# A change to a kernel

A Trainium2 kernel in Tile for eight cores. Each change is traced through the code before it is run; then its result is given, and at the end why.

## The inputs

From the reference program:

~~~python
D_MODEL = 1024
BATCH = 1
SEQ = 512
DEPTH = 2
GRID_W = 64
CTX_LEN = 256
HEAD_DIM = 64
ATTN_W = D_MODEL // 2
N_Q_HEADS = ATTN_W // HEAD_DIM
N_KV_HEADS = max(1, N_Q_HEADS // 4)
GQA_GROUP = N_Q_HEADS // N_KV_HEADS
KV_W = N_KV_HEADS * HEAD_DIM
ROPE_AXIS_DIM = HEAD_DIM // 2
ROPE_THETA = 10000.0
Q_BLOCK = 128
FOURIER_W = D_MODEL // 4
FOURIER_GROUPS = 4
FOURIER_GROUP_DIM = FOURIER_W // FOURIER_GROUPS
HYENA_W = D_MODEL - ATTN_W - FOURIER_W
HYENA_BANDS = 16
HYENA_EMB = 1 + 2 * HYENA_BANDS
HYENA_FILTER_W = 64
HYENA_FAST_DECAY = 0.3
HYENA_SLOW_DECAY = 1.5
HYENA_TARGET = 1e-2
MIX_W = ATTN_W + FOURIER_W + HYENA_W
Q0 = 0
K0 = ATTN_W
V0 = K0 + KV_W
F0 = V0 + KV_W
H0 = F0 + FOURIER_W
IN_W = H0 + 3 * HYENA_W
D_FF = int(math.ceil(8 * D_MODEL / 3 / 128)) * 128
NORM_EPS = 1e-6
kernel_name = 'hybrid_attn_fourier_hyena_dit'
~~~

The reference program's inputs, by name, type and shape, before any split over the cores:

~~~text
x: bfloat16 [1, 512, 1024]
c: bfloat16 [1, 1024]
ctx: bfloat16 [1, 256, 1024]
c_ctx: bfloat16 [1024]
w_mod: bfloat16 [2, 1024, 6144]
b_mod: bfloat16 [2, 6144]
g_pre_mix: bfloat16 [2, 1024]
g_post_mix: bfloat16 [2, 1024]
g_pre_ffn: bfloat16 [2, 1024]
g_post_ffn: bfloat16 [2, 1024]
w_in: bfloat16 [2, 1024, 1792]
g_q: bfloat16 [2, 64]
g_k: bfloat16 [2, 64]
w_fourier: bfloat16 [2, 256, 256]
w_hy_conv: bfloat16 [2, 3, 768]
b_hy_conv: bfloat16 [2, 768]
hy_w1: bfloat16 [2, 33, 64]
hy_b1: bfloat16 [2, 64]
hy_fr1: bfloat16 [2, 64]
hy_w2: bfloat16 [2, 64, 64]
hy_b2: bfloat16 [2, 64]
hy_fr2: bfloat16 [2, 64]
hy_w3: bfloat16 [2, 64, 512]
hy_bias: bfloat16 [2, 256]
w_out: bfloat16 [2, 1024, 1024]
w_up: bfloat16 [2, 1024, 5632]
w_ffn_conv: bfloat16 [2, 3, 5632]
b_ffn_conv: bfloat16 [2, 5632]
w_down: bfloat16 [2, 2816, 1024]
~~~

## The kernel

This version passes the check below. Parts that the changes do not touch are left out, as marked.

~~~python
import math
import ml_dtypes
import numpy as np
from concourse import bass, mybir
F32 = mybir.dt.float32
F16 = mybir.dt.float16
BF16 = mybir.dt.bfloat16
AF = mybir.ActivationFunctionType
OP = mybir.AluOpType
AX = mybir.AxisListType
GROUPS = [list(range(8))]
EPS = 1e-6
def input_shard_spec():
    return {}
def make_constants():
    L = 512
    n = np.arange(L, dtype=np.float64)
    fa = 2 * np.pi * np.outer(n, n + 0.5) / 1024.0
    fd = np.stack([np.cos(fa), -np.sin(fa)], axis=1).reshape(4, 128, 2, L).transpose(1, 0, 2, 3)
    odd = 2 * np.pi * np.outer(n + 0.5, n + 0.5) / 1024.0
    sc = np.stack([np.cos(odd), np.sin(odd)], axis=1)
    sc = sc.reshape(4, 128, 2, L).transpose(1, 0, 2, 3)
    ev = 2 * np.pi * (np.outer(n, n) % L) / L
    cs = np.stack([np.cos(ev), np.sin(ev)], axis=1)
    cs = cs.reshape(4, 128, 2, L).transpose(1, 0, 2, 3)
    c64 = 2 * np.pi * (np.outer(np.arange(64), np.arange(64)) % 64) / 64.0
    ch = np.concatenate([np.cos(c64), -np.sin(c64)], axis=0) / 8.0
    ch = np.stack([ch[:, 0:32], ch[:, 32:64]], axis=0)
    f32 = np.float32
    zs, decays = [], []
    deltas = np.abs(np.linspace(math.log(1e-2) / 1.5, math.log(1e-2) / 0.3, 256, dtype=f32))
    for ln in (512, 256):
        t = np.linspace(0.0, 1.0, ln, dtype=f32)[:, None]
        bands = np.linspace(1e-4, 15, 16, dtype=f32)
        ang = (f32(2.0 * math.pi) * np.arange(ln, dtype=f32)[:, None] / f32(ln) * bands[None, :]).astype(f32)
        zs.append(np.concatenate([t, np.cos(ang), -np.sin(ang)], axis=-1).T)
        dec = np.exp(-t * deltas[None, :]).astype(f32)
        both = np.stack([dec, dec], axis=1)
        both[0, 1, :] = 0.0
        decays.append(both)
    z = np.concatenate(zs, axis=1).astype(f32)
    zh = z.astype(np.float16)
    z = np.concatenate([zh, (z - zh.astype(f32)).astype(np.float16)], axis=0)
    dec = np.concatenate(decays, axis=0).reshape(6, 128, 2, 8, 32).transpose(3, 1, 0, 2, 4)
    dec = np.ascontiguousarray(dec).astype(f32)
    inv = 10000.0 ** (-np.arange(0, 32, 2, dtype=np.float64) / 32)
    pos = np.arange(512)
    ar = np.outer(pos // 64, inv)
    ac = np.outer(pos % 64, inv)
    cos = np.concatenate([np.cos(ar), np.cos(ar), np.cos(ac), np.cos(ac)], axis=1)
    sin = np.concatenate([-np.sin(ar), np.sin(ar), -np.sin(ac), np.sin(ac)], axis=1)
    cos = np.concatenate([cos, np.ones((256, 64))], axis=0)
    sin = np.concatenate([sin, np.zeros((256, 64))], axis=0)
    rope = np.stack([cos, sin], axis=0).reshape(2, 6, 128, 64).transpose(2, 0, 1, 3)
    c = np.ascontiguousarray
    return dict(
        sc=c(sc).astype(np.float16),
        cs=c(cs).astype(np.float16),
        ch=c(ch).astype(np.float16),
        z=c(z),
        dec=dec,
        rope=c(rope).astype(np.float16),
        fd=c(fd).astype(np.float16),
        ident=np.eye(128, dtype=f32).astype(ml_dtypes.bfloat16),
    )
def kernel(tc, ins, outs):
    nc = tc.nc
    out = outs[0]
    pid = nc.partition_id()
    const = {k: nc.inline_tensor(v, name="k_" + k) for k, v in make_constants().items()}
    ds = bass.ds
    V, S, P, T, D = nc.vector, nc.scalar, nc.gpsimd, nc.tensor, nc.sync
    with (
        tc.sbuf_pool(name="cst", bufs=1) as cst,
        tc.sbuf_pool(name="wts", bufs=1) as wts,
        tc.sbuf_pool(name="act", bufs=1) as act,
        tc.sbuf_pool(name="wrk", bufs=2) as wrk,
        tc.psum_pool(name="ps", bufs=1) as ps,
    ):
        def mm(name, dtype=F32):
            return ps.tile([128, 512 if dtype == F32 else 1024], dtype, tag="mm", bufs=4, name=name)
        def big(name):
            return ps.tile([128, 1024], F32, tag="big", bufs=2, name=name)
        def warm(n):
            pw = mm("p_warm")
            for _ in range(n):
                T.matmul(pw[:], ones16[:], zeros[:], start=True, stop=True)
        def half(name):
            return ps.tile([128, 512], F32, tag="big", bufs=2, name=name)
        hold = [None]
        box = {}
        def after(token):
            hold[0] = token
        def behind(token, inst):
            if token is not None:
                tc.add_manual_dep(
                    inst.ins,
                    token.ins.name,
                    mybir.DependencyInfo(mybir.DependencyClass.Sync, mybir.DependencyReason.DATA),
                    reason="behind an arrival",
                )
        loaded = [None]
        def load(out, in_, eng=None):
            inst = (eng or D).dma_start(out=out, in_=in_)
            if hold[0] is not None:
                tc.add_manual_dep(
                    inst.ins,
                    hold[0].ins.name,
                    mybir.DependencyInfo(mybir.DependencyClass.Sync, mybir.DependencyReason.DATA),
                    reason="loads leave the queues to the exchange",
                )
            loaded[0] = inst
        def load_wmod(l, c0, c1, tag, bufs):
            w = wts.tile([128, 2048 if tag == "wf" else 8192], BF16, tag=tag, bufs=bufs, name="wmod")
            return w[:, 0 : c1 - c0], ins["w_mod"][l, ds(pid * 128, 128), c0:c1]
        def load_win(l):
            wa = wts.tile([128, 8, 256], BF16, tag="wa", bufs=1, name="wa")
            wh = wts.tile([128, 8, 96], BF16, tag="wh", bufs=1, name="wh")
            return wa, wh
        def start_win(l, w, part=(0, 1)):
            wa, wh = w
            src = ins["w_in"][l, :, :].rearrange("(k p) n -> p k n", p=128)
            if 0 in part:
                load(out=wa[:, :, 0:64], in_=src[:, :, ds(pid * 64, 64)])
                load(out=wa[:, :, 64:128], in_=src[:, :, ds((pid // 4) * 64 + 512, 64)])
                load(out=wa[:, :, 128:192], in_=src[:, :, ds((pid // 4) * 64 + 640, 64)])
                load(out=wa[:, :, 192:256], in_=src[:, :, ds((pid // 2) * 64 + 768, 64)])
            if 1 in part:
                for n in range(3):
                    load(out=wh[:, :, 32 * n : 32 * n + 32], in_=src[:, :, ds(pid * 32 + 1024 + 256 * n, 32)])
        idb = cst.tile([128, 128], BF16, name="idb")
        r0 = cst.tile([2, 128], BF16, name="r0")
        rm = cst.tile([96, 128], BF16, name="rm")
        ra = cst.tile([16, 128], BF16, name="ra")
        rb = cst.tile([48, 128], BF16, name="rb")
        rhy = cst.tile([4, 128], BF16, name="rhy")
        xob = act.tile([96, 1024], BF16, name="xob")
        wma, wma_src = load_wmod(0, 0, 2048, "wf", 1)
        first = cst.tile([1, 2], F32, name="first")
        P.memset(first[:], 0.0)
        startup = tc.manual_schedule(
            engines={
                mybir.EngineType.DVE,
                mybir.EngineType.Activation,
                mybir.EngineType.PE,
                mybir.EngineType.Pool,
            }
        )
        startup.__enter__()
        S.activation(first[:, 0:1], first[:, 1:2], AF.Silu)
        zt = act.tile([66, 768], F16, name="zt", tag="sq", bufs=1)
        w1b = cst.tile([66, 2, 64], BF16, name="w1b")
        load(out=zt[:], in_=const["z"][:, :], eng=P)
        for h in range(2):
            load(out=w1b[33 * h : 33 * h + 33], in_=ins["hy_w1"][:, :, :].rearrange("l e f -> e l f"), eng=P)
        for n, name in enumerate(("hy_b1", "hy_fr1", "hy_b2", "hy_fr2")):
            load(out=rhy[n : n + 1, :], in_=ins[name][:, :].rearrange("l f -> (l f)").unsqueeze(0), eng=P)
        load(out=idb[:], in_=const["ident"][:, :])
        load(out=r0[0:1, :], in_=ins["c"][0:1, ds(pid * 128, 128)], eng=S)
        load(out=r0[1:2, :], in_=ins["c_ctx"][ds(pid * 128, 128)].unsqueeze(0), eng=S)
        load(out=wma, in_=wma_src)
        load(out=xob[0:64, :], in_=ins["x"][0, ds(pid * 64, 64), :])
        load(out=xob[64:96, :], in_=ins["ctx"][0, ds(pid * 32, 32), :])
        csl = cst.tile([128, 2], F16, name="csl")
        p = mm("p_r0", BF16)
        T.transpose(p[:, 0:2], r0[:], idb[0:2, 0:2])
        S.activation(csl[:], p[:, 0:2], AF.Silu)
        load(out=rm[:], in_=ins["b_mod"][:, :].rearrange("l (s p) -> (l s) p", p=128))
        load(out=ra[:], in_=ins["g_pre_mix"][:, :].rearrange("l (j p) -> (l j) p", p=128))
        w_in = [load_win(0), None]
        HY = 0
        w2d = cst.tile([128, 128], BF16, name="w2d")
        V.memset(w2d[:], 0.0)
        for l in range(2):
            load(out=w2d[64 * l : 64 * l + 64, 64 * l : 64 * l + 64], in_=ins["hy_w2"][l, :, :])
        w3b = cst.tile([128, 2, 32], BF16, name="w3b")
        dec = cst.tile([128, 6, 2, 32], F32, name="dec")
        hyb = cst.tile([128, 2, 32], BF16, name="hyb")
        sc = cst.tile([128, 4, 2, 512], F16, name="sc")
        rope = cst.tile([128, 2, 6, 64], F16, name="rope")
        gqk = cst.tile([128, 2, 2, 64], BF16, name="gqk")
        rh = cst.tile([8, 96], BF16, name="rh")
        cs = cst.tile([128, 4, 2, 512], F16, name="cs")
        fd = wts.tile([128, 4, 2, 512], F16, tag="wu", bufs=1, name="fd")
        ch = cst.tile([128, 32], F16, name="ch")
        rf = cst.tile([16, 352], BF16, name="rf")
        ident = cst.tile([128, 128], F32, name="ident")
        V.tensor_copy(ident[:], idb[:])
        id16 = cst.tile([128, 128], F16, name="id16")
        V.tensor_copy(id16[:], idb[:])
        mhalf = cst.tile([128, 16], F32, name="mhalf")
        V.memset(mhalf[:], -0.5)
        ones16 = cst.tile([128, 128], F16, name="ones16")
        V.memset(ones16[:], 1.0)
        zeros = cst.tile([128, 512], F16, name="zeros")
        V.memset(zeros[:], 0.0)
        eps = cst.tile([128, 1], F32, name="eps")
        V.memset(eps[:], EPS)
        onesb = cst.tile([128, 128], BF16, name="onesb")
        V.memset(onesb[:], 1.0)
        ones32 = cst.tile([96, 128], F32, name="ones32")
        V.memset(ones32[:], 1.0)
        def modulate_start(parts, every, meanwhile=lambda: None):
            p, cols, mine = modulate_mm(parts)
            return modulate_send(parts, every, cols, mine, meanwhile)
        def modulate_mm(parts):
            p = mm("p_mod")
            cols = sum(w.shape[1] // 128 for _, _, w in parts)
            mine = cst.tile([128, 2 * cols], F32, name=f"mine{cols}")
            c0 = 0
            for _, _, w in parts:
                for n in range(w.shape[1] // 128):
                    T.matmul(
# ... lines 214 to 217 left out
            return p, cols, mine
        def modulate_send(parts, every, cols, mine, meanwhile=lambda: None):
            ef = every[:, :, 0 : 2 * cols]
            with tc.collective(replica_groups=GROUPS, shared_outs=[ef], sems=1) as cc:
                (recv,) = cc.sems
                inc = cc.remote_dma_broadcast_einops(ef, mine[:], remote_sem=recv, repeat="R p f -> S p R f")
                meanwhile()
                box["token"] = cc.wait_inc(recv, inc, acquire=[ef])
            return parts, cols, ef
        def modulate_finish(state):
            parts, cols, ef = state
            res = cst.tile([128, cols, 2], F32, name=f"res{cols}")
            V.tensor_reduce(res[:].rearrange("p c v -> p (c v)"), ef.rearrange("p r f -> p f r"), AX.X, OP.add)
            c0 = 0
            where = {}
            for l, s0, w in parts:
                n = w.shape[1] // 128
                for k in range(n // 8):
# ... lines 236 to 240 left out
        def pre_gain(mod, l, s_sh, gain):
            g = cst.tile([128, 8, 2], F32, name="gsc", tag="gsc", bufs=4)
            gb = gain.unsqueeze(2).to_broadcast([128, 8, 2])
            V.scalar_tensor_tensor(g[:], mod[l, s_sh + 1], 1.0, gb, OP.add, OP.mult)
            return g, mod[l, s_sh]
        def post_gain(mod, l, s, gain):
            g = cst.tile([128, 8, 2], F32, name="gpo", tag="gpo", bufs=4)
            V.tensor_tensor(g[:], mod[l, s], gain.unsqueeze(2).to_broadcast([128, 8, 2]), OP.mult)
            return g
        xc = act.tile([128, 8, 96], F32, name="xc")
        gt = act.tile([128, 3, 8, 96], F16, name="gt")
        P.memset(gt[96:128, 2, :, :], 0.0)
        ssx = cst.tile([128, 96], F32, name="ssx")
        def over_j(ap, nj=8):
            return ap.unsqueeze(1).to_broadcast([128, nj, ap.shape[-1]])
        def side(ap, v, w):
            return ap[:, :, v : v + 1].to_broadcast([128, ap.shape[1], w])
        def col_sum(p1, col, sq, ntk, js=range(8), first=True, last=True):
            for j in js:
                T.matmul(
                    p1[0:ntk, col : col + 1], sq[:, j, 0:ntk], onesb[:, 0:1], start=first and j == js[0], stop=last and j == js[-1]
                )
        def rsqrt(src, ntk, name):
            r = wrk.tile([96, 1], F32, name="r", tag=name)
            box["first"] = V.tensor_scalar(r[0:ntk], src, 1.0 / 1024, EPS, OP.mult, OP.add)
            P.tensor_tensor(r[0:ntk], r[0:ntk], mhalf[0:ntk, 0:1], OP.pow)
            return r
        def spread(r, ntk, name):
            dg = wrk.tile([96, 96], F32, name="dg", tag="dg", bufs=1)
            V.tensor_scalar_mul(dg[0:ntk, 0:ntk], ident[0:ntk, 0:ntk], r[0:ntk])
            p2 = mm(name)
            T.matmul(p2[:, 0:ntk], ones32[0:ntk, :], dg[0:ntk, 0:ntk], start=True, stop=True)
            return p2
        NJ = 6
        def exchange(ox, oc, meanwhile=lambda: None):
            hx = act.tile([128, 8, 512], F16, tag="hx", bufs=1, name="hx")
            hc = act.tile([128, 8, 256], F16, tag="hc", bufs=1, name="hc")
            sends = [(hx[:, 0:4], ox[:, 0:4]), (hx[:, 4:8], ox[:, 4:8])]
            if oc is not None:
                sends.append((hc[:], oc[:]))
            with tc.collective(replica_groups=GROUPS, shared_outs=[d for d, _ in sends], sems=len(sends)) as cc:
                incs = [
                    cc.remote_dma_broadcast_einops(
                        d.rearrange("p j (r t) -> p j r t", r=8), o, remote_sem=sem, repeat="R p j t -> S p j R t"
                    )
                    for (d, o), sem in zip(sends, cc.sems)
                ]
                meanwhile()
                for (d, _), sem, inc in zip(sends, cc.sems, incs):
                    box["token"] = cc.wait_inc(sem, inc, acquire=[d])
            return hx, hc
        def gained(pre, ntk):
            g = pre[0]
            xg = act.tile([128, 8, 96], F32, name="xg", tag="xg", bufs=1)
            P.tensor_tensor(xg[:, :, 0:64], xc[:, :, 0:64], side(g, 0, 64), OP.mult)
            if ntk == 96:
                P.tensor_tensor(xg[:, :, 64:96], xc[:, :, 64:96], side(g, 1, 32), OP.mult)
            return xg
        SPLIT = ((0, 5), (5, 8))
        def all_sum(p, sq, ntk, js=range(8), first=True, last=True):
            for j in js:
                T.matmul(p[:, 0:ntk], onesb[:], sq[:, j, 0:ntk], start=first and j == js[0], stop=last and j == js[-1])
        def norm_factor(src, ntk, name):
            r = wrk.tile([128, 96], F32, name="r", tag=name, bufs=1)
            S.activation(r[:, 0:ntk], src, AF.Abs_reciprocal_sqrt, bias=eps[:], scale=1.0 / 1024)
            return r
        def advance(halves, ga, pre, ntk, xg=None, dst=None, table=AF.Silu, meanwhile=lambda: None):
            with tc.manual_schedule(
                engines={mybir.EngineType.DVE, mybir.EngineType.Pool, mybir.EngineType.Activation, mybir.EngineType.PE}
            ):
                return advance_body(halves, ga, pre, ntk, xg, dst, table, meanwhile)
        def advance_body(halves, ga, pre, ntk, xg, dst, table, meanwhile):
            sq = act.tile([128, 8, 96], BF16, name="sqn", tag="sqn")
            m2 = act.tile([128, 8, 96], BF16, name="m2n", tag="m2", bufs=1)
            xm = act.tile([128, 8, 96], BF16, name="xmn", tag="qn", bufs=1)
            m = act.tile([128, 8, 96], F32, name="mres", tag="mres")
            p1 = mm("p_st")
            for a, (j0, j1) in enumerate(SPLIT):
# ... lines 319 to 323 left out
                if ntk == 96:
                    V.tensor_tensor(m[:, js, 64:96], pv[:, :, 64:96], side(ga[:, js], 1, 32), OP.mult)
            if dst is not None:
                r1 = norm_factor(p1[:, 0:ntk], ntk, "rs1")
                for js in (slice(0, 4), slice(4, 8)):
# ... lines 329 to 343 left out
            mg = act.tile([128, 8, 96], F32, name="mg", tag="m1", bufs=1)
# ... lines 345 to 348 left out
            t = wrk.tile([128, 96], F32, name="t", tag="tss", bufs=1)
# ... lines 350 to 359 left out
            ox = act.tile([128, 8, 64], F16, name="ox", tag="ox", bufs=1)
# ... lines 361 to 367 left out
            if ntk == 96:
                oc = act.tile([128, 8, 32], F16, name="oc", tag="oc", bufs=1)
# ... lines 370 to 377 left out
            if table is not None:
                touch = cst.tile([1, 1], F32, name="touch", tag="touch", bufs=1)
# ... lines 380 to 383 left out
        def filter_hidden():
            rcb = cst.tile([128, 4], F32, name="rcy")
# ... lines 386 to 388 left out
            fsc = cst.tile([128, 2], F32, name="fsc")
# ... lines 390 to 392 left out
            fsb = cst.tile([128, 2], F32, name="fsb")
# ... lines 394 to 397 left out
            h1 = act.tile([128, 768], F16, name="h1", tag="qn", bufs=1)
            h2 = wrk.tile([128, 768], F16, name="h2", tag="pr")
            w1s = w1b[:].rearrange("e l f -> e (l f)")
            pairs = ((w1s, zt, h1), (w2d[:], h1, h2))
            def hidden_stage(stage):
# ... lines 403 to 406 left out
                t = act.tile([128, 768], F32, name="ft", tag="m1", bufs=1)
                k = act.tile([128, 768], F32, name="fk", tag="m2", bufs=1)
# ... lines 409 to 411 left out
                def last(eng=V):
                    eng.tensor_scalar(k[:], t[:], magic, magic, OP.add, OP.subtract)
                    eng.tensor_tensor(t[:], t[:], k[:], OP.subtract)
                    S.activation(dst[:], t[:], AF.Sin, scale=6.283185)
                return last
            return h2, hidden_stage
        def filter_taps(h2):
            pm = wrk.tile([128, 4, 3, 2, 32], F16, name="pm", tag="ptt")
            snorm = cst.tile([128, 3, 32], F32, name="snorm")
            abs_ = []
            def case_taps(case):
# ... lines 423 to 432 left out
                hd = wrk.tile([128, 4, 2, 32], F32, name="hd", tag="hd", bufs=3)
# ... lines 434 to 439 left out
                ab = wrk.tile([128, 4, 2, 32], F16, name="ab", tag="ab", bufs=3)
# ... lines 441 to 459 left out
        def filter_spectra(pm):
            kr = cst.tile([128, 4, 3, 32], F32, name="kr")
            ki = cst.tile([128, 4, 3, 32], F32, name="ki")
# ... lines 463 to 477 left out
        def spectra_scaled(snorm, kr, ki, pfs):
            sb = snorm[:].rearrange("p a c -> p (a c)").unsqueeze(1).to_broadcast([128, 4, 96])
            for k, pf in zip((kr, ki), pfs):
                V.tensor_tensor(
                    k[:].rearrange("p j a c -> p j (a c)"), pf[:, 0:384].rearrange("p (j f) -> p j f", j=4), sb, OP.mult
                )
            hyb32 = cst.tile([128, 2, 32], F32, name="hyb32")
            P.tensor_scalar(hyb32[:], hyb[:], 1.0 / 32.0, None, OP.mult)
            for case, l in enumerate((0, 1, 0)):
                P.tensor_tensor(
                    kr[:, :, case, :], kr[:, :, case, :], hyb32[:, l, :].unsqueeze(1).to_broadcast([128, 4, 32]), OP.add
                )
        def rope_tables(l, token=None):
            cg = cst.tile([128, 6, 2, 64], F32, name="cg", tag="cg", bufs=1)
            sg = cst.tile([128, 6, 2, 64], F32, name="sg", tag="sg", bufs=1)
# ... lines 493 to 506 left out
        every = act.tile([128, 8, 96], F32, name="everya", tag="gr", bufs=1)
        sq0 = act.tile([128, 8, 96], BF16, name="sqn", tag="sqn")
        ssq0 = cst.tile([96, 1], F32, name="ssq0")
        junk = act.tile([96, 1024], F16, name="junk", tag="qkt", bufs=1)
        rmc = cst.tile([128, 96], F32, name="rmc")
        rca = cst.tile([128, 16], F32, name="rca")
        xg = act.tile([128, 8, 96], F32, name="xg", tag="xg", bufs=1)
        def first_norm():
# ... lines 515 to 522 left out
            xn = act.tile([96, 1024], F16, name="xn", tag="cx", bufs=1)
# ... lines 524 to 539 left out
        load(
            out=dec[:].rearrange("p t h c -> p (t h c)"),
            in_=const["dec"][ds(pid, 1), :, :, :, :].rearrange("o p t h c -> p (o t h c)"),
        )
        w3src = ins["hy_w3"][:, :, :].rearrange("l e f -> (l e) f")
        load(out=w3b[:, 0, :], in_=w3src[:, ds(pid * 32, 32)])
        load(out=w3b[:, 1, :], in_=w3src[:, ds(pid * 32 + 256, 32)])
        load(out=rope[:], in_=const["rope"][:, :, :, :])
        for q, name in enumerate(("g_q", "g_k")):
            load(out=gqk[:, :, q, :], in_=ins[name][:, :].partition_broadcast(128))
        load(out=rh[0:6, :].rearrange("a (g c) -> a g c", g=3), in_=ins["w_hy_conv"][:, :, :].rearrange("l t (g c) -> (l t) g c", g=3)[:, :, ds(pid * 32, 32)])
        load(out=rh[6:8, :].rearrange("a (g c) -> a g c", g=3), in_=ins["b_hy_conv"][:, :].rearrange("l (g c) -> l g c", g=3)[:, :, ds(pid * 32, 32)])
        hold[0] = None
        mod = modulate_finish(mod)
        g0, sh0 = pre_gain(mod, 0, 0, rca[:, 0:8])
        ox = act.tile([128, 8, 64], F16, name="ox", tag="ox", bufs=1)
        oc = act.tile([128, 8, 32], F16, name="oc", tag="oc", bufs=1)
# ... lines 557 to 570 left out
        def first_squares():
            S.activation(sq0[:], xc[:], AF.Square)
            p2 = mm("p_st")
            all_sum(p2, sq0, 96)
            S.copy(ssx[:], p2[:, 0:96])
        warm(8)
        def all_taps():
            taps, case_taps = filter_taps(box["h2"])
            for case in range(3):
                case_taps(case)
            box["taps"] = taps
        startup.__exit__(None, None, None)
        def load_wout(l):
            wo = wts.tile([128, 8, 1024], BF16, tag="wo", bufs=1, name="wo")
            wf = wts.tile([128, 2, 1024], BF16, tag="wf", bufs=1, name="wf")
            return wo, wf
        def start_wf(l, w):
            wo, wf = w
            load(out=wf[:], in_=ins["w_out"][l, 512:768, :].rearrange("(t p) n -> p t n", p=128))
        def start_wout(l, w):
            wo, wf = w
            load(out=wo[0:64, :, :], in_=ins["w_out"][l, 0:512, :].rearrange("(s p) n -> p s n", p=64))
            load(out=wo[96:128, :, 0:256], in_=ins["w_fourier"][l, :, :].rearrange("(r k) n -> k r n", k=32))
            load(out=wo[64:96, :, :], in_=ins["w_out"][l, 768:1024, :].rearrange("(s p) n -> p s n", p=32))
        def load_wup(l):
            return wts.tile([128, 8, 2, 352], BF16, tag="wu", bufs=1, name="wu")
        def start_wup(l, wu):
            src = ins["w_up"][l, :, :].rearrange("(k p) n -> p k n", p=128)
            for gv in range(2):
                load(out=wu[:, :, gv, :], in_=src[:, :, ds(pid * 352 + gv * 2816, 352)])
        def load_wdown(l, i, part=(0, 8), wd=None):
            m = 128 if i < 2 else 96
            if wd is None:
                wd = wts.tile([128, 8, 1024], BF16, tag="wd", bufs=3, name="wd")
            rows = ins["w_down"][l, :, :].rearrange("(r q) n -> q r n", q=352)
            rs = slice(*part)
            load(out=wd[0:m, rs, :], in_=rows[128 * i : 128 * i + m, rs, :])
            return wd
        after(box["token"])
        start_win(0, w_in[0], (1,))
        load(out=ch[:], in_=const["ch"][ds(pid % 2, 1), :, :].rearrange("o p c -> p (o c)"))
        load(out=hyb[:], in_=ins["hy_bias"][:, ds(pid * 32, 32)].partition_broadcast(128))
        w_out = [load_wout(0), None]
        load(out=fd[:], in_=const["fd"][:, :, :, :])
        load(out=sc[:], in_=const["sc"][:, :, :, :])
        start_wf(0, w_out[0])
        load(out=cs[:], in_=const["cs"][:, :, :, :])
        wmb, wmb_src = load_wmod(0, 2048, 6144, "wd", 3)
# ... lines 619 to 621 left out
        for gv in range(2):
            load(
                out=rf[6 * gv : 6 * gv + 6, :],
                in_=ins["w_ffn_conv"][:, :, ds(pid * 352 + gv * 2816, 352)].rearrange("l t c -> (l t) c"),
            )
            load(out=rf[12 + 2 * gv : 14 + 2 * gv, :], in_=ins["b_ffn_conv"][:, ds(pid * 352 + gv * 2816, 352)])
        wmb1, wmb1_src = load_wmod(1, 0, 6144, "wd", 3)
        load(out=wmb1, in_=wmb1_src)
        start_wout(0, w_out[0])
        w_up = [load_wup(0), None]
        w_down = [[load_wdown(0, 0, (0, 4))], []]
        def alltoall(dst, src):
            with tc.collective(replica_groups=GROUPS, shared_outs=[dst], sems=1) as cc:
                (recv,) = cc.sems
                inc = cc.remote_dma_broadcast_einops(dst, src, remote_sem=recv, rearrange="R p S f -> S p R f")
                box["token"] = cc.wait_inc(recv, inc, acquire=[dst])
        def mixer(*args):
            with tc.manual_schedule(
                engines={mybir.EngineType.PE, mybir.EngineType.DVE, mybir.EngineType.Activation, mybir.EngineType.Pool}
            ):
                return mixer_body(*args)
        def mixer_body(l, hx, hc, cg, sg):
# ... lines 644 to 646 left out
            mix = act.tile([128, 8, ntk], F16, name="mix", tag="mix", bufs=1)
            def tok(t, j):
                if t < 4:
                    return hx[:, j, 128 * t : 128 * t + 128]
                return hc[:, j, 128 * (t - 4) : 128 * (t - 3)]
            vf = act.tile([128, 6, 128], F16, name="vf", tag="vf", bufs=1)
            qk = act.tile([128, 6, 2, 64], F16, name="qk", tag="qk", bufs=1)
            live = {}
            def project(b):
# ... lines 656 to 672 left out
                sq = wrk.tile([128, 2, nq, 64], F32, name="sq", tag="sqq")
                S.activation(sq[:], pv[:, :, c0:128].rearrange("p u (q d) -> p u q d", d=64), AF.Square)
                S.copy(vf[:, bs, 0 : c1 - 128], pv[:, :, 128:c1])
                ssq = wrk.tile([128, 2 * nq], F32, name="ssq", tag="ssq")
# ... lines 677 to 679 left out
            def rotate(b):
# ... lines 681 to 683 left out
                m1 = wrk.tile([128, 2, nq, 64], F32, name="m1", tag="m1q")
                m2 = wrk.tile([128, 2, nq, 64], F32, name="m2", tag="m2q")
# ... lines 686 to 693 left out
            def scale(b):
                ssq, q0, nq, m1 = live.pop(b)
                V.tensor_tensor(
                    qk[:, 2 * b : 2 * b + 2, q0:2, :],
                    m1[:],
                    ssq[:].rearrange("p (t q) -> p t q", q=nq).unsqueeze(3).to_broadcast([128, 2, nq, 64]),
                    OP.mult,
                )
            cx = act.tile([96, 512], F32, name="cx", tag="cx", bufs=1)
            cc_ = act.tile([96, 256], F32, name="cc_", tag="cc_", bufs=1)
            u16 = act.tile([32, 768], F16, name="u16", tag="u16", bufs=1)
            phs = {}
            HW = ((cx, 512, 0, hx), (cc_, 256, 512, hc))
            def hyena_in(w):
                dst, n, off, src = HW[w]
                ph = mm("p_h")
                for j in range(8):
                    T.matmul(ph[0:96, 0:n], wh[:, j, :], src[:, j, :], start=j == 0, stop=j == 7)
                phs[w] = ph
                S.activation(dst[:], ph[0:96, 0:n], AF.Identity, bias=hw[3], scale=hw[1])
            def hyena_conv(w, part):
                dst, n, off, src = HW[w]
                pt = phs[w][0:96, 0:n]
                if part == 0:
                    V.scalar_tensor_tensor(dst[:, 1:n], pt[:, 0 : n - 1], hw[0], dst[:, 1:n], OP.mult, OP.add)
                else:
                    V.scalar_tensor_tensor(dst[:, 0 : n - 1], pt[:, 1:n], hw[2], dst[:, 0 : n - 1], OP.mult, OP.add)
            def hyena_gate(w):
                dst, n, off, src = HW[w]
                V.tensor_tensor(u16[:, off : off + n], dst[32:64, :], dst[64:96, :], OP.mult)
            qkt = act.tile([64, 2, 768], F16, name="qkt", tag="qkt", bufs=1)
            def heads_x():
                for q in (1, 0):
                    pt = mm("p_qkt", F16)
                    for t in range(4):
                        T.transpose(pt[0:64, 128 * t : 128 * t + 128], qk[:, t, q, :], id16[:])
                    if q == 1:
                        V.tensor_copy(qkt[:, q, 0:512], pt[0:64, 0:512])
                    else:
                        S.copy(qkt[:, q, 0:512], pt[0:64, 0:512])
            def heads_ctx():
                pt = mm("p_qkc", F16)
                q0 = l
                for q in range(q0, 2):
                    for t in range(2):
                        T.transpose(pt[0:64, 256 * q + 128 * t : 256 * q + 128 * t + 128], qk[:, 4 + t, q, :], id16[:])
                V.tensor_copy(
                    qkt[:, q0:2, 512:768], pt[0:64, 256 * q0 : 512].rearrange("p (q t) -> p q t", t=256)
                )
            o16 = act.tile([128, 6, 64], F16, name="o16", tag="o16", bufs=1)
            def scores(t):
# ... lines 745 to 752 left out
                mx = wrk.tile([128, 1], F32, name="mx", tag="mx", bufs=3)
                V.reduce_max(mx[:], pss[:, 0:wid], axis=AX.X)
                V.tensor_scalar_mul(mx[:], mx[:], -0.125)
                pr = wrk.tile([128, 768], F16, name="pr", tag="pr")
                sm = wrk.tile([128, 1], F32, name="sm", tag="sm", bufs=3)
                S.activation(pr[:, 0:wid], pss[:, 0:wid], AF.Exp, bias=mx[:], scale=0.125, accum_out=sm[:])
                live[t] = pr, sm
            def flip(t, eng):
                pr, sm = live[t]
                n = 6 if t < 4 else 2
                ppt = mm("p_pt", F16)
                for i in range(n):
                    T.transpose(ppt[:, 128 * i : 128 * i + 128], pr[:, 128 * i : 128 * i + 128], id16[:])
                ptt = wrk.tile([128, 768], F16, name="ptt", tag="ptt")
                if eng is V:
                    V.tensor_copy(ptt[:, 0 : 128 * n], ppt[:, 0 : 128 * n])
                else:
                    S.copy(ptt[:, 0 : 128 * n], ppt[:, 0 : 128 * n])
                live[t] = ptt, sm
            def weigh(t):
                ptt, sm = live.pop(t)
                chunks = range(6) if t < 4 else range(4, 6)
                V.reciprocal(sm[:], sm[:])
                po = mm("p_o")
                for n, c in enumerate(chunks):
                    T.matmul(
                        po[:, 0:64], ptt[:, 128 * n : 128 * n + 128], vf[:, c, 0:64], start=n == 0, stop=n == len(chunks) - 1
                    )
                V.tensor_scalar_mul(o16[:, t, :], po[:, 0:64], sm[:])
            def attn_out(w):
                t0, ntl = ((0, 4), (4, 2))[w]
                lo, hi = ((0, 64), (64, 96))[w]
                pt = mm("p_ot", F16)
                for t in range(ntl):
                    T.transpose(pt[0:64, 128 * t : 128 * t + 128], o16[:, t0 + t, :], id16[:])
                V.tensor_copy(mix[0:64, :, lo:hi], pt[0:64, 0 : 128 * ntl].rearrange("p (r t) -> p r t", r=8))
            ut = act.tile([128, 4, 2, 32], F16, name="ut", tag="ut", bufs=1)
            def hyena_turn():
                pu = mm("p_ut", F16)
                for t in range(6 if l == 0 else 4):
                    T.transpose(pu[:, 32 * t : 32 * t + 32], u16[:, 128 * t : 128 * t + 128], id16[0:32, 0:32])
                V.tensor_copy(ut[:, :, 0, :], pu[:, 0:128].rearrange("p (t c) -> p t c", c=32))
                if l == 0:
                    V.tensor_copy(ut[:, 0:2, 1, :], pu[:, 128:192].rearrange("p (t c) -> p t c", c=32))
# ... lines 797 to 811 left out
            def hyena_middle(pd):
                kr, ki, _ = box["spectra"]
                ab = act.tile([128, 4, 2, 2, 32], F16, name="yab", tag="yab", bufs=1)
                t1 = act.tile([128, 4, 2, 2, 32], F32, name="t1", tag="m1", bufs=1)
                t2 = act.tile([128, 4, 2, 2, 32], F32, name="t2", tag="m2", bufs=1)
# ... lines 817 to 851 left out
            gg = act.tile([128, 768], F16, name="gg", tag="gg", bufs=1)
            def fourier_in(w):
                n = (512, 256)[w]
                t0, ntl = ((0, 4), (4, 2))[w]
                pg = mm("p_g")
                for q in range(2):
                    for t in range(ntl):
                        rhs = cs[:, t, q, :] if w == 0 else cs[:, t, q, 0:512:2]
                        T.matmul(pg[64 * q : 64 * q + 64, 0:n], vf[:, t0 + t, 64:128], rhs, start=t == 0, stop=t == ntl - 1)
                S.activation(gg[:, 512 * w : 512 * w + n], pg[:, 0:n], AF.Copy, scale=1.0 / math.sqrt(n))
            def fourier_out(w):
                n = (512, 256)[w]
                pq = mm("p_fy")
                T.matmul(pq[96:128, 0:n], ch[:], gg[:, 512 * w : 512 * w + n], start=True, stop=True)
                lo, hi = ((0, 64), (64, 96))[w]
                S.copy(mix[96:128, :, lo:hi], pq[96:128, 0:n].rearrange("p (r t) -> p r t", r=8))
            touch = cst.tile([1, 1], F32, name="touch", tag="touch", bufs=1)
            if l == 0:
# ... lines 870 to 872 left out
                rch = cst.tile([96, 8], F32, name="rch")
# ... lines 874 to 981 left out
            rec = act.tile([128, 8, ntk], F16, name="mixr", tag="mixr", bufs=1)
# ... lines 983 to 988 left out
            warm(3 if l == 0 else 7)
            wo, wf = w_out[l]
            pf = mm("p_ff")
            for t in range(2):
                for r in range(8):
                    T.matmul(
                        pf[:, ntk * t : ntk * t + ntk],
                        wo[96:128, r, 128 * t : 128 * t + 128],
                        rec[96:128, r, :],
                        start=r == 0,
                        stop=r == 7,
                    )
            ff = act.tile([128, 2, ntk], F16, name="ff", tag="u16", bufs=1)
            S.copy(ff[:].rearrange("p t n -> p (t n)"), pf[:, 0 : 2 * ntk])
            pb = [half("p_mix"), half("p_mix")]
            for a, (j0, j1) in enumerate(SPLIT):
                for j in range(j0, j1):
                    for r in range(8):
                        T.matmul(
                            pb[a][:, ntk * (j - j0) : ntk * (j - j0 + 1)],
                            wo[0:96, r, 128 * j : 128 * j + 128],
                            rec[0:96, r, :],
                            start=j == j0 and r == 0,
                            stop=False,
                        )
                for j in range(j0, j1):
                    for t in range(2):
                        T.matmul(
                            pb[a][:, ntk * (j - j0) : ntk * (j - j0 + 1)],
                            wf[:, t, 128 * j : 128 * j + 128],
                            ff[:, t, :],
                            start=False,
                            stop=j == j1 - 1 and t == 1,
                        )
            return pb
        def ffn(*args):
            with tc.manual_schedule(
                engines={mybir.EngineType.PE, mybir.EngineType.DVE, mybir.EngineType.Activation, mybir.EngineType.Pool}
            ):
                return ffn_body(*args)
        def ffn_body(l, hx, hc, fill):
            wu, wd = w_up[l], w_down[l]
            ntk = 96 if l == 0 else 64
            fcn = [0]
            rec = act.tile([128, 3, 8, ntk], F16, name="gr", tag="gr", bufs=1)
            pb = [half("p_dn"), half("p_dn")]
            def up(i):
                m = 128 if i < 2 else 96
                for n, lo, hi, src in ((512, 0, 64, hx), (256, 64, 96, hc))[: 2 if l == 0 else 1]:
                    cv = []
                    pus = [mm("p_u"), mm("p_u")]
                    for j0, j1 in ((0, 4), (4, 8)) if i == 0 and lo == 0 else ((0, 8),):
                        for gv in range(2):
                            for j in range(j0, j1):
                                T.matmul(
                                    pus[gv][0:m, 0:n],
                                    wu[:, j, gv, 128 * i : 128 * i + m],
                                    src[:, j, :],
                                    start=j == 0,
                                    stop=j == 7,
                                )
                    for gv in range(2):
                        c = act.tile([128, 512], F32, name="fc", tag=("qn", "m1", "m2", "sq")[fcn[0] % 4], bufs=1)
                        fcn[0] += 1
                        k0 = 6 * gv + 3 * l
                        kb = 12 + 2 * gv + l
                        S.activation(
                            c[0:m, 0:n],
                            pus[gv][0:m, 0:n],
                            AF.Identity,
                            bias=rcf[0:m, i, kb : kb + 1],
                            scale=rcf[0:m, i, k0 + 1 : k0 + 2],
                        )
                        cv.append(c)
                    for gv in range(2):
                        k0 = 6 * gv + 3 * l
                        c = cv[gv][0:m, 0:n]
                        pu = pus[gv][0:m, 0:n]
                        w0, w2 = rcf[0:m, i, k0 : k0 + 1], rcf[0:m, i, k0 + 2 : k0 + 3]
                        V.scalar_tensor_tensor(c[:, 1:n], pu[:, 0 : n - 1], w0, c[:, 1:n], OP.mult, OP.add)
                        V.scalar_tensor_tensor(c[:, 0 : n - 1], pu[:, 1:n], w2, c[:, 0 : n - 1], OP.mult, OP.add)
                        if gv == 0:
                            S.activation(c, c, AF.Silu)
                    V.tensor_tensor(
                        gt[0:m, i, :, lo:hi],
                        cv[0][0:m, 0:n].rearrange("p (r t) -> p r t", r=8),
                        cv[1][0:m, 0:n].rearrange("p (r t) -> p r t", r=8),
                        OP.mult,
                    )
            def down(i):
                m = 128 if i < 2 else 96
                for j in range(8):
                    a = int(j >= SPLIT[1][0])
                    o = ntk * (j - SPLIT[a][0])
                    for r in range(8):
                        T.matmul(
                            pb[a][:, o : o + ntk],
                            wd[i][0:m, r, 128 * j : 128 * j + 128],
                            rec[0:m, i, r, :],
                            start=i == 0 and r == 0 and j == SPLIT[a][0],
                            stop=i == 2 and r == 7 and j == SPLIT[a][1] - 1,
                        )
            fill(0)
            if l == 0:
                after(box["token"])
                wd.append(load_wdown(0, 1))
                wd.append(load_wdown(0, 2))
            up(0)
            alltoall(rec[:, 0], gt[:, 0, :, 0:ntk])
            up(1)
            alltoall(rec[:, 1], gt[:, 1, :, 0:ntk])
            fill(1)
            up(2)
            alltoall(rec[:, 2], gt[:, 2, :, 0:ntk])
            touch = cst.tile([1, 1], F32, name="touch", tag="touch", bufs=1)
            S.activation(touch[:], gt[0:1, 2, 7, ntk - 1 : ntk], AF.Abs_reciprocal_sqrt)
            for i in range(3):
                down(i)
            return pb
        def fill_mod():
            p = mm("p_rb_", BF16)
            T.transpose(p[:, 0:48], rb[:], idb[0:48, 0:48])
            rcb = cst.tile([128, 48], F32, name="rcb")
            V.tensor_copy(rcb[:], p[:, 0:48])
            box["rcb"] = rcb
            box["p_mod"] = modulate_mm([(0, 2, wmb)])
        def fill_mod1():
            box["p_mod1"] = modulate_mm([(1, 0, wmb1)])
        def send_mod():
            _, cols, mine = box["p_mod"]
            every = act.tile([128, 8, 96], F32, name="everyb", tag="sq", bufs=1)
            box["mod"] = modulate_send([(0, 2, wmb)], every, cols, mine)
        def send_mod1():
            _, cols, mine = box["p_mod1"]
            every = act.tile([128, 8, 96], F32, name="every1", tag="gr", bufs=1)
            box["mod1"] = modulate_send([(1, 0, wmb1)], every, cols, mine)
        def fill_gains():
            rcb = box["rcb"]
            mod = modulate_finish(box["mod"])
            box[0] = [
                None,
                post_gain(mod, 0, 2, rcb[:, 0:8]),
                pre_gain(mod, 0, 3, rcb[:, 16:24]),
                post_gain(mod, 0, 5, rcb[:, 32:40]),
            ]
            box["xg"] = gained(box[0][2], 96)
        def fill_conv():
            p = mm("p_rf", BF16)
            rcf = cst.tile([128, 3, 16], F32, name="rcf")
            for i in range(3):
                m = 128 if i < 2 else 96
                T.transpose(p[0:m, 16 * i : 16 * i + 16], rf[:, 128 * i : 128 * i + m], idb[0:16, 0:16])
            for i in range(3):
                m = 128 if i < 2 else 96
                V.tensor_copy(rcf[0:m, i, :], p[0:m, 16 * i : 16 * i + 16])
            box["rcf"] = rcf
        spectra = []
        pb = mixer(0, hx, hc, cg, sg)
        rcf = box["rcf"]
        after(box["token"])
        start_wup(0, w_up[0])
        load_wdown(0, 0, (4, 8), w_down[0][0])
        hx, hc = advance(pb, box[0][1], box[0][2], 96, box["xg"])
        cg, sg = box["rope"]
        def fill_ffn(step):
            if step == 0:
                send_mod1()
                return
            rcb = box["rcb"]
            mod = modulate_finish(box["mod1"])
            box[1] = [
                pre_gain(mod, 1, 0, rca[:, 8:16]),
                post_gain(mod, 1, 2, rcb[:, 8:16]),
                pre_gain(mod, 1, 3, rcb[:, 24:32]),
                post_gain(mod, 1, 5, rcb[:, 40:48]),
            ]
            box["xg"] = gained(box[1][0], 96)
        pb = ffn(0, hx, hc, fill_ffn)
        after(box["token"])
        w_in[1] = load_win(1)
        w_out[1] = load_wout(1)
        start_wf(1, w_out[1])
        start_win(1, w_in[1])
        hx, hc = advance(pb, box[0][3], box[1][0], 96, box["xg"], table=None)
        after(box["token"])
        start_wout(1, w_out[1])
        w_up[1] = load_wup(1)
        start_wup(1, w_up[1])
        w_down[1].append(load_wdown(1, 0))
        pb = mixer(1, hx, hc, cg, sg)
        after(box["token"])
        w_down[1].append(load_wdown(1, 1))
        hx, hc = advance(pb, box[1][1], box[1][2], 64, box["xg"])
        after(box["token"])
        w_down[1].append(load_wdown(1, 2))
        pb = ffn(1, hx, hc, lambda step: None)
        yt = act.tile([128, 8, 64], BF16, name="yt")
        advance(pb, box[1][3], None, 64, dst=yt)
        yb = act.tile([64, 1024], BF16, name="yb", tag="xob")
        py = mm("p_out", BF16)
        yall = wts.tile([64, 2, 8, 512], BF16, tag="wo", bufs=1, name="yall")
        for a in range(2):
            for j in range(4 * a, 4 * a + 4):
                T.transpose(py[0:64, 128 * j : 128 * j + 128], yt[:, j, :], idb[:])
            (V.tensor_copy if a else S.copy)(yb[:, 512 * a : 512 * a + 512], py[0:64, 512 * a : 512 * a + 512])
        parts = [yall[:, a] for a in range(2)]
        with tc.collective(replica_groups=GROUPS, shared_outs=parts, sems=2) as cc:
            incs = [
                cc.remote_dma_broadcast_einops(
                    parts[a], yb[:, 512 * a : 512 * a + 512], remote_sem=cc.sems[a], repeat="R p f -> S p R f"
                )
                for a in range(2)
            ]
            for a in range(2):
                cc.wait_inc(cc.sems[a], incs[a], acquire=[parts[a]])
        for a in range(2):
            D.dma_start(out=out[0, :, 512 * a : 512 * a + 512].rearrange("(r p) c -> p r c", p=64), in_=parts[a])
~~~

## The check

Each version is built for the chip and then run in the instruction-level simulator with its race detector on. The run must end, and the outputs must be finite and agree with the reference within bounds. A version can fail by a data race, a semaphore race, a deadlock, NaN or inf, wrong values, a read of memory that it has not written, or a refusal by the build. The simulator fills memory that was never written with NaN and refuses most reads of bytes that still belong to an earlier tile. Tile gives a tile its slot at its first write; tiles of one tag take their slots in the order in which the code first writes them, while other ready work may be reordered; a deadlock over slots is found when the kernel is built. The race detector takes semaphore waits and drains, with what follows from them, as order. Queue order serves between TensorE's matmuls and transposes, except in the row-tile case below; on another engine it does not order a compute instruction's write after an earlier compute instruction's read, whatever the distance. It also counts as data races, when nothing orders them, two engines on one PSUM bank and 32-partition quadrant, reads included; two matmuls from different row tiles of one tiling mode into one bank and quadrant; and two Pool instructions in which different Q7 cores both read or both write the same 16 partitions, the cores being counted from each operand's start partition. A wait on an engine's compute instruction covers its earlier compute instructions. Most reads of SBUF or PSUM bytes last written under another tensor's name are refused, padding included.

## Change 1, to the kernel above

~~~diff
--- before.py
+++ after.py
@@ -2,6 +2,7 @@
 import ml_dtypes
 import numpy as np
 from concourse import bass, mybir
+from concourse.replica_groups import get_cc_xor_peer_info
 F32 = mybir.dt.float32
 F16 = mybir.dt.float16
 BF16 = mybir.dt.bfloat16
@@ -1192,14 +1193,29 @@
                 T.transpose(py[0:64, 128 * j : 128 * j + 128], yt[:, j, :], idb[:])
             (V.tensor_copy if a else S.copy)(yb[:, 512 * a : 512 * a + 512], py[0:64, 512 * a : 512 * a + 512])
         parts = [yall[:, a] for a in range(2)]
+        for a in range(2):
+            V.tensor_copy(yall[:, a, 0, :], yb[:, 512 * a : 512 * a + 512])
         with tc.collective(replica_groups=GROUPS, shared_outs=parts, sems=2) as cc:
-            incs = [
-                cc.remote_dma_broadcast_einops(
-                    parts[a], yb[:, 512 * a : 512 * a + 512], remote_sem=cc.sems[a], repeat="R p f -> S p R f"
-                )
-                for a in range(2)
-            ]
-            for a in range(2):
-                cc.wait_inc(cc.sems[a], incs[a], acquire=[parts[a]])
+            for arm in tc.SwitchCoreId([mybir.EngineType.Pool]):
+                me = arm.logical % 8
+                for a in range(2):
+                    if me:
+                        to = get_cc_xor_peer_info(arm.logical % 128, me, node_id_4=arm.node_id_4)
+                        cc.remote_dma(
+                            parts[a][:, me, :],
+                            yb[:, 512 * a : 512 * a + 512],
+                            remote_sem=cc.sems[a],
+                            pid=to.peer_pid,
+                            routing_id=to.peer_routing_id,
+                            dma_engine_mask=to.peer_dma_mask,
+                        )
+                if not me:
+                    cc.wait_entry_barrier(synchronizes=parts)
+                    for a in range(2):
+                        inc = sum(
+                            get_cc_xor_peer_info(arm.logical % 128 + r, r, node_id_4=arm.node_id_4).peer_dma_mask.bit_count()
+                            for r in range(1, 8)
+                        )
+                        cc.wait_inc(cc.sems[a], inc, acquire=[parts[a]])
         for a in range(2):
             D.dma_start(out=out[0, :, 512 * a : 512 * a + 512].rearrange("(r p) c -> p r c", p=64), in_=parts[a])
~~~

### Trace

1. The hunks, in order.
   - Hunk 1 imports `get_cc_xor_peer_info`. It touches no buffer.
   - Hunk 2a adds two `V.tensor_copy(yall[:, a, 0, :], yb[...])`. They write 64 partitions x 512 bf16 in block 0 of each half of `yall` (pool tag `wo`, bufs=1).
   - Hunk 2b removes the two `remote_dma_broadcast_einops` sends into all of `parts[a]`, and the two `wait_inc` that every core executed.
   - Hunk 2c adds `for arm in tc.SwitchCoreId([Pool])`. Arms with `me` nonzero issue two `cc.remote_dma` into `parts[a][:, me, :]` of a peer. The arm with `me == 0` does `wait_entry_barrier` and two `wait_inc` on `cc.sems[0]` and `cc.sems[1]`.
   - The last two lines, `D.dma_start(out=out[0, :, ...], in_=parts[a])`, are unchanged and stand outside the switch.

2. The local copies. `yb` is [64, 1024] bf16, and `yb[:, 512a : 512a+512]` is written by S for a=0 and by V for a=1. `yall[:, a, 0, :]` is [64, 512] bf16, so the shapes match. Both operands are SBUF, start at partition 0, and share a dtype, which is legal on the Vector engine. The a=0 copy reads what S wrote, and Tile emits that cross-engine wait. The a=1 copy reads what V wrote just before. The Trainium skill's VectorE page warns that the drain does not make a same-engine read-after-write safe; these are ordinary tracked tiles outside any critical section, so the dependency is visible to Tile. That closes it.

3. The slot of `yall`. A tile takes its slot at its first write, which is now the V copy at a=0. The slot held `wo` of layer 1, [128, 8, 1024] bf16, which is 16384 bytes per partition. `yall` is 2 x 8 x 512 x 2 = 16384 bytes, so the space is unchanged. The last readers of `wo` are the matmuls in `mixer(1, ...)`, long before `yt` exists. The release of `wo` precedes the copy, and no slot cycle appears.

4. Destination arithmetic, arm by arm. Arm 1: `me = 1`, the xor peer of logical 1 by 1 is 0, and the destination is `parts[a][:, 1, :]`. Arm 4: 4 xor 4 = 0, destination block 4. Arm 7: 7 xor 7 = 0, destination block 7. Arm 0 sends nothing. So core 0 receives blocks 1 to 7 and has block 0 from its own copy: eight blocks, 64 rows each, 512 rows. The rearrange `"(r p) c -> p r c"` with p=64 puts block r at rows 64r to 64r+63, which is the token order of `ins["x"][0, ds(pid * 64, 64), :]`. Core 0 assembles the right output.

5. Semaphore totals on core 0. For each a, the wait asks for the sum over r = 1..7 of the bit counts of the masks that senders r compute with `get_cc_xor_peer_info(r, r)`. The senders use `arm.logical % 128` = r with `me` = r, so the masks have the same arguments, apart from `node_id_4`, which is the same within one group. Each a has its own semaphore, and only one wait is made on each, at the full total. Does an intermediate arrival satisfy it? Not if each mask bit counts as one increment, since the total is then the sum of all seven senders. That matches how the Trainium skill's DMA page describes completion: each participating engine posts its own increment after its data. How `cc.remote_dma` itself counts is not printed, but the two sides agree with each other.

6. Entry ordering. The core-0 arm calls `cc.wait_entry_barrier(synchronizes=parts)`; the sending arms call none. Can a sender write core 0's `yall` while core 0 still reads `wo`? That depends on whether `remote_dma` waits for the entry barrier itself. The old broadcast also showed no explicit barrier, so a send may bring its own, with the explicit call serving the arm that sends nothing. The printed lines do not decide this, so it stays a possible race and carries little weight.

7. Removed waits. Before, every core ran `cc.wait_inc(cc.sems[a], incs[a], acquire=[parts[a]])` after all eight cores broadcast to all eight. That wait did two things on each core: it ordered the final DMA, and it accompanied the arrival of all eight blocks in `yall`. After the change, arms 1 to 7 neither receive nor wait.

8. What the final DMA reads on a core other than 0. The DMA is `in_=parts[a]`, with `parts[a] = yall[:, a]`, shape [64, 8, 512]. It is not inside the switch, so every core runs it. On core 1 the writers of `yall` are as follows.
   - Block 0 of each half is written by the V copy, with core 1's own rows.
   - Blocks 1 to 7 have no local writer. Core 1's own `cc.remote_dma(parts[a][:, 1, :], ...)` lands in core 0's memory, not in core 1's.
   - No remote core sends to core 1, since every xor leads to 0.
   
   So of 8192 bytes per partition in each half, 1024 are written under the name `yall` and 7168 are not.

9. What lies in those bytes? For half a=0, block 1 starts at byte 1024 of the slot, and for a=1 the unwritten run is bytes 9216 to 16383. Layer 1's `start_wout` wrote `wo[0:64, :, :]`, that is all 16384 bytes on partitions 0 to 63, precisely the partitions the DMA reads. They hold `w_out` rows under the earlier tile's name. Does declaring `shared_outs=parts` write them on core 1? It names the regions the collective exchanges; no data movement comes from it, and core 1 runs no `acquire`. Hence the DMA on cores 1 to 7 reads bytes last written under another tensor's name, which the check refuses. Core 4 is the same: only block 0 is written. Core 7 is the same.

10. Would it matter if only core 0's output were compared? The read itself is refused on the other cores, before any comparison. Without the refusal, `out` on cores 1 to 7 would carry the core's own 64 rows at rows 0 to 63 and weight values elsewhere, which is finite but wrong.

11. Remaining places. Could core 0 hang? All seven senders issue both halves without depending on core 0's later work, so its waits can be met. Is the Pool engine legal for these sends? A DMA from SBUF to SBUF needs no PSUM access. `yb` is not rewritten after the sends, so no reuse hazard follows. The legality of waits that exist in only one arm is a builder matter that the lines do not show.

12. Weighing. Core 0 is traced as complete and correctly counted. The unguarded `D.dma_start` on cores 1 to 7 reads seven of eight blocks left by `wo`, on every schedule. The missing visible barrier on the senders is only possible, and so is a builder refusal of arm-dependent waits. The forecast is a refused read of another tile's data at the final store on a core other than 0.

Verdict before the run: it reads memory that it has not written, or goes out of bounds (chance of passing: 17 in 100).

### Result

The version read memory that it had not written, or went out of bounds.

~~~text
concourse.bass_interp.WorkerFailure: Worker process crashed during simulation: 2 (exit code 1), 3 (exit code 1), 4 (exit code 1), 5 (exit code 1), 6 (exit code 1), 7 (exit code 1), 8 (exit code 1)
Worker 2 raised RuntimeError: Attempt to read data for sbuf tensor yall_2645 (id: 276) accessed memory that's potentially conflicting with
- wo_1642 (line 585, id: 190)
(The other workers' errors are in this exception's `raised`, and on stderr.)
~~~

## Trying a fix

Step 9 found it: on workers 2 to 8, cores 1 to 7, the final store reads `yall_2645` (id 276) over bytes of `wo_1642` (line 585, id 190). Only core 0 gathers blocks 1 to 7, so a repair must confine the store to it.

~~~diff
--- before.py
+++ after.py
@@ -1218,4 +1218,8 @@
                         )
                         cc.wait_inc(cc.sems[a], inc, acquire=[parts[a]])
-        for a in range(2):
-            D.dma_start(out=out[0, :, 512 * a : 512 * a + 512].rearrange("(r p) c -> p r c", p=64), in_=parts[a])
+        for arm in tc.SwitchCoreId([mybir.EngineType.Pool]):
+            if arm.logical % 8 == 0:
+                for a in range(2):
+                    P.dma_start(
+                        out=out[0, :, 512 * a : 512 * a + 512].rearrange("(r p) c -> p r c", p=64), in_=parts[a]
+                    )
~~~

Only core 0 reads the gathered halves now, after the join and so after the largest announced count. The store moves to the Pool queue, the one engine the switch names. Cores 1 to 7 leave `out` unwritten, which fails if the check compares every core. The builder may also object to empty arms, and the first refusal may have hidden a wrong count or a missing entry barrier. A pass is somewhat more likely than not. Chance of passing: 62 in 100.

The patched version passed the check.

The pass confirms the guarded store, and that the check accepts a version that never stores `out` on cores 1 to 7; the patched version was not run on a chip. The patch cures the fault: the stale read is gone and the one-core gather stays. Change 1 had already given up full outputs elsewhere; the patch now stores nothing there, and it moves the store from the `D` queue to Pool's. The try's "must" is too strong: filling all eight blocks on every core by the broadcast, as the first kernel did, would also remove the stale read, but would give up the one-core gather. The try ties names and numbers to workers 2 to 8, but the text printed is "Worker 2 raised".

## Why change 1 failed

The rule that decides, from the check's text and the message, is that most reads of SBUF or PSUM bytes last written under another tensor's name are refused, this store's read among them. It applies on each core separately, because what a core sends to core 0 writes nothing in its own `yall`.

In the first kernel the broadcast filled all eight blocks on every core.

By the code, a chip would merely read these valid stale bytes on cores 1 to 7, and core 0's result would be complete. The stale bytes do no harm only if the other cores' `out` goes unused.

The trace in hindsight. Steps 8 and 9 decided it. Recounted, 1024 + 7168 = 8192 bytes per half, and the runs starting at bytes 1024 and 9216 are right.

Step 7 is false in "neither receive nor wait": after the join, the store on cores 1 to 7 waits for the largest count over the arms, to which the join pads theirs. They only receive nothing, which leaves the cause intact. Steps 1 and 7 also speak of `cc.wait_inc` as run on every core: it executes nothing here, and only declares the count for which later uses of the buffers in `acquire=` wait.

Steps 4 and 5 rest on the unprinted `get_cc_xor_peer_info`, and step 9 on a guess about `shared_outs`. The patched version leaves the gather as it was and passed, which agrees with steps 4 and 5.

Step 6's doubt, the senders without a printed barrier, is in the patched version too, which drew no race. Step 11's doubt about arm-dependent waits is settled for the builder: the kernel built.

To carry over. When an exchange to all cores becomes a gather to one, check every read of the buffer after the per-core switch: cores that receive nothing still run it, here over bytes that hold an earlier tile's data.
